# A change to a kernel

A Trainium2 kernel in raw Bass. Each change is traced through the code before it is run; then its result is given, and at the end why.

## The inputs

From the reference program:

~~~python
D_MODEL = 1024
BATCH = 1
SEQ = 512
DEPTH = 1
DEC_BATCH = 8
DEC_SEQ = 4
PAST_LEN = 2048
PAGE_SIZE = 128
HEAD_DIM = 64
RWKV_HEADS = D_MODEL // (2 * HEAD_DIM)
C_A = RWKV_HEADS * HEAD_DIM
R_DECAY = 32
R_ICLR = 32
R_GATE = 96
RW_IN = 3 * C_A + R_DECAY + R_ICLR + R_GATE
NSA_HEADS = D_MODEL // (2 * HEAD_DIM)
NSA_KV_HEADS = 2
NSA_GROUP = NSA_HEADS // NSA_KV_HEADS
C_B = NSA_HEADS * HEAD_DIM
KV_W = 2 * NSA_KV_HEADS * HEAD_DIM
CMP_LEN = 32
CMP_STRIDE = 16
CMP_RATIO = CMP_LEN // CMP_STRIDE
CMP_HIDDEN = HEAD_DIM
SEL_BLOCK = 64
N_SEL = 16
WINDOW = 512
Q_BLOCK = 64
OFF_Q = RW_IN
OFF_KVC = OFF_Q + C_B
OFF_KVS = OFF_KVC + KV_W
OFF_KVW = OFF_KVS + KV_W
OFF_NG = OFF_KVW + KV_W
OFF_MG = OFF_NG + 3 * NSA_HEADS
N_IN = OFF_MG + 2 * D_MODEL
N_GROUPS = 4
EXPERTS_PER_GROUP = 8
N_EXPERTS = N_GROUPS * EXPERTS_PER_GROUP
TOP_K = 2
D_EXPERT = D_MODEL // 2
MOE_BLOCK = 128
RMS_EPS = 1e-6
GN_EPS = 64e-5
NEG_INF = -1e30
FORCE_SCORE = 1e6
F32 = jnp.float32
~~~

The reference program's inputs, by name, type and shape:

~~~text
x_prompt: float32 [1, 512, 1024]
x_sample: float32 [8, 4, 1024]
cache_cmp_kv: float32 [1, 160, 128, 2, 2, 64]
cache_slc_kv: float32 [1, 160, 128, 2, 2, 64]
cache_win_kv: float32 [1, 8, 512, 2, 2, 64]
state_wkv: float32 [1, 8, 8, 64, 64]
state_shift: float32 [1, 8, 1696]
page_table: int32 [8, 16]
norm1: float32 [1, 1024]
w_in: float32 [1, 1024, 5048]
mu_shift: float32 [1, 1696]
w0: float32 [1, 512]
w_decay_up: float32 [1, 32, 512]
a0: float32 [1, 512]
w_iclr_up: float32 [1, 32, 512]
w_gate_up: float32 [1, 96, 512]
k_k: float32 [1, 512]
k_a: float32 [1, 512]
r_k: float32 [1, 8, 64]
ln_x_w: float32 [1, 512]
ln_x_b: float32 [1, 512]
q_norm: float32 [1, 64]
kc_norm: float32 [1, 64]
ks_norm: float32 [1, 64]
kw_norm: float32 [1, 64]
cmp_pe_k: float32 [1, 32, 64]
cmp_w1_k: float32 [1, 32, 64, 64]
cmp_b1_k: float32 [1, 64]
cmp_w2_k: float32 [1, 64, 64]
cmp_pe_v: float32 [1, 32, 64]
cmp_w1_v: float32 [1, 32, 64, 64]
cmp_b1_v: float32 [1, 64]
cmp_w2_v: float32 [1, 64, 64]
w_branch_a: float32 [1, 512, 1024]
w_branch_b: float32 [1, 512, 1024]
w_out: float32 [1, 1024, 1024]
norm2: float32 [1, 1024]
w_route_group: float32 [1, 1024, 4]
b_route_group: float32 [1, 4]
w_route_expert: float32 [1, 1024, 32]
b_route_expert: float32 [1, 32]
w_exp_gate: float32 [1, 32, 1024, 512]
w_exp_up: float32 [1, 32, 1024, 512]
w_exp_down: float32 [1, 32, 512, 1024]
~~~

## The kernel

This version passes the check below. Parts that the changes do not touch are left out, as marked.

~~~python
from contextlib import ExitStack
import concourse.bass as bass
from concourse import mybir
import numpy as np
F32 = mybir.dt.float32
F32R = mybir.dt.float32r
I32 = mybir.dt.int32
U32 = mybir.dt.uint32
ALU = mybir.AluOpType
ACT = mybir.ActivationFunctionType
AX_X = mybir.AxisListType.X
P = 128
D = 1024
KC = D // P
TPR, NB, TS = 512, 8, 4
TSM = NB * TS
T = TPR + TSM
TH = T // 2
HD = 64
RW_IN = 1696
CH = 64
NCH = TPR // CH + 1
TP = NCH * CH
LV = 5
PAGE, NPAGES, PAST = 128, 16, 2048
NKC_P = (TPR - 32) // 16 + 1
# ... lines 27 to 29 left out
NE, CAP = 32, 64
# ... lines 31 to 34 left out
RMS_EPS, GN_EPS = 1e-6, 64e-5
# ... lines 36 to 39 left out
def shape_constants():
# ... lines 41 to 51 left out
    c["eye2"] = (s == t)
    lv = []
    for l in range(1, LV + 1):
        b = 2 ** l
        lv.append((s // (2 * b) == t // (2 * b)) & (s // b % 2 == 0) & (t // b % 2 == 1))
    c["levels"] = np.concatenate(lv, 1)
# ... lines 58 to 64 stand in the diff
    b4, g, m, st = p // 32, p // 16 % 2, p // 4 % 4, p % 4
    nb = np.arange(TSM)
    new = [(nb[None, :] // TS == (4 * h + b4)[:, None]) & (nb[None, :] % TS <= st[:, None]) for h in range(2)]
    c["new_s"] = np.concatenate([np.where(x, 0.0, NEG) for x in new], 1)
    c["win_old"] = np.where(np.arange(TS)[None, :] > st[:, None], 0.0, NEG)
    c["sumheads"] = (b4[:, None] == b4[None, :]) & (g[:, None] == g[None, :]) & (st[:, None] == st[None, :])
    n = np.arange(P)[:, None] * 16
# ... lines 72 to 85 left out
    out, at, cols = {}, 0, []
# ... lines 87 to 92 left out
CONST_AT, CONSTS = shape_constants()
# ... lines 94 to 105 left out
        self.eng, self.sem, self.n = eng, sem, 0
# ... lines 107 to 114 left out
def project_inputs(nc, io, PS, sem, cst, z, scr):
    with ExitStack() as ctx:
        def t(name, shape, dt=F32):
# ... lines 118 to 135 left out
        for s, (kind, width, src) in enumerate(slabs):
# ... lines 137 to 148 left out
        FIRST = 4
# ... lines 150 to 160 left out
        root_in, root_out = sem("p1_root_in"), sem("p1_root_out")
# ... lines 162 to 177 left out
        with nc.Block() as block:
            @block.sync
            def _(sp):
# ... lines 181 to 188 left out
                for s in range(1, len(slabs)):
# ... lines 190 to 194 left out
                    kind, wd, src = slabs[s]
# ... lines 196 to 241 left out
            def _(pe):
                for i, (s, kind, a, m, b) in enumerate(units):
# ... lines 244 to 254 left out
                    if kind == "T":
                        src = xg if k < FIRST else hT
# ... lines 257 to 288 left out
            def _(act):
# ... lines 290 to 294 left out
                def root(k):
                    m, nh, lo = norm_rows(k)
                    act.wait_ge(root_in, k + 2)
                    nc.scalar.activation(ssh[m, 0:nh], ssh[m, 0:nh], ACT.Sqrt).then_inc(root_out, 1)
                act.wait_ge(zeroed, 1)
                for i, (s, kind, a, m, b) in enumerate(units):
# ... lines 301 to 309 left out
                    if a == 4:
                        rows = slice(0, P)
                        if kind == "kvwg":
                            rows = slice(0, 64)
                            nc.scalar.activation(gate[64:96, k % NEV, :], quarter_psum(i)[64:96, 0:24], ACT.Sigmoid).then_inc(gated, 1)
                        nc.scalar.activation(ev[rows, k % NEV, 0:P], quarter_psum(i)[rows], ACT.Copy).then_inc(evac_act, 1)
                    elif kind == "kvwg":
                        nc.scalar.activation(gate[0:m, k % NEV, :], unit_psum(i)[:, 256:280], ACT.Sigmoid).then_inc(gated, 1)
# ... lines 318 to 326 left out
            def _(dve):
# ... lines 328 to 331 left out
                    nc.vector.tensor_scalar(xg[:, c, :], xT[:, c, :], io["P"]("norm1", c), None, ALU.mult).then_inc(xg_ready, 1)
# ... lines 333 to 338 left out
                dve.sem_inc(root_in, 1)
                dve.wait_ge(root_out, 1)
# ... lines 341 to 353 left out
                for i, (s, kind, a, m, b) in enumerate(units):
# ... lines 355 to 371 left out
                    dve.sem_inc(root_in, 1)
                    dve.wait_ge(root_out, k + 2)
# ... lines 374 to 377 left out
def compress_weights(hold):
    def part(at, width):
        return hold[:, at:at + width]
    return (part(0, 4096).rearrange("p (k l f) -> p k l f", k=2, l=32), part(4096, 256).rearrange("p (k n) -> p k n", k=2),
            part(4352, 64).rearrange("p (k l) -> p k l", k=2), part(4416, HD))
def gate_rows(io, u, n=1):
    return io["y2_dram"].rearrange("r n -> (r n)").rearrange("(u p t) -> p u t", p=P, t=T)[:, u:u + n]
def rwkv(nc, io, PS, sem, cst, z, hold, table, scr):
    Pm = io["P"]
    with ExitStack() as ctx:
        def t(name, shape, dt=F32):
            return ctx.enter_context(nc.sbuf_tensor(name, shape, dt))
        zrk = hold[:].rearrange("p (c s) -> p c s", c=8)
        zvl = t("r_zvl", [P, 6, TP])
        r_, k_, v_ = zrk[:, 0:4, :], zrk[:, 4:8, :], zvl[:, 0:4, :]
# ... lines 393 to 395 left out
        sp2 = t("r_sp2", [P, 4, TP])
        lw, a_, L, kk = z[:, 0:4, :], z[:, 4:8, :], z[:, 8:12, :], sp2[:, :, :]
        g_ = t("r_g", [P, 4, TP])
# ... lines 399 to 401 left out
        BD = t("r_BD", [P, 4, TP])
        KD = t("r_KD", [P, 4, TP])
        E3 = t("r_E3", [P, 4, TP])
        tw, sg = E3[0:32, 0, 0:T], E3[0:96, 1, 0:T]
# ... lines 406 to 410 left out
        wc = t("r_wc", [P, 4, NCH - 1 + NB])
# ... lines 412 to 418 left out
        def part(width):
            taken[0] += width
            return scr[:, taken[0] - width:taken[0]]
        tok = [part(768).rearrange("p (k a s) -> p k a s", k=3, a=4),
               spare[:, 0:768].rearrange("p (k a s) -> p k a s", k=3, a=4)]
        spare2 = z[:, 8:14, :].rearrange("p a s -> p (a s)")
        G = [part(1024).rearrange("p (k a b s) -> p k a b s", k=2, a=4, b=2)] + [ap.rearrange("p (k a b s) -> p k a b s", k=2, a=4, b=2)
                                               for ap in (spare[:, 768:1792], spare2[:, 0:1024])]
        TB = [part(512).rearrange("p (a b s) -> p a b s", a=4, b=2)] + [ap.rearrange("p (a b s) -> p a b s", a=4, b=2)
                                              for ap in (spare[:, 1792:2304], spare2[:, 1024:1536])]
        NT = [part(4 * LV * CH).rearrange("p (a l s) -> p a l s", a=4, l=LV),
              spare2[:, 1536:1536 + 4 * LV * CH].rearrange("p (a l s) -> p a l s", a=4, l=LV)]
        X = sp2
        U0 = part(256).rearrange("p (a s) -> p a s", a=4)
        U = part(256).rearrange("p (a s) -> p a s", a=4)
        S = t("r_S", [P, 4, HD])
# ... lines 435 to 442 stand in the diff
        mixed, lora_in, lora_mm = sem("r_mixed"), sem("r_lora_in"), sem("r_lora_mm")
        lora_out, kk2_ready, kk_mm, kk_used = sem("r_lora_out"), sem("r_kk2"), sem("r_kkmm"), sem("r_kkused")
        L_ready, exps, ops_ready, e3_free = sem("r_L"), sem("r_exps"), sem("r_ops"), sem("r_e3free")
        bonus_in, bonus_mm, bonus_out = sem("r_bonus_in"), sem("r_bonus_mm"), sem("r_bonus_out")
        gram, gram_out, tok_out = sem("r_gram"), sem("r_gram_out"), sem("r_tok_out")
        x_mm, x_out = (sem("r_xa_mm"), sem("r_xb_mm")), (sem("r_xa_out"), sem("r_xb_out"))
        t_mm, t_out = (sem("r_ta_mm"), sem("r_tb_mm")), (sem("r_ta_out"), sem("r_tb_out"))
        nt_out = sem("r_nt_out")
        u0_mm, u0_out, u_mm, u_out = sem("r_u0_mm"), sem("r_u0_out"), sem("r_u_mm"), sem("r_u_out")
        y_mm, y_out, s_mm, s_out = sem("r_y_mm"), sem("r_y_out"), sem("r_s_mm"), sem("r_s_out")
        sat_mm, sat_out, exp_out, sf_mm, sf_out = (sem("r_sat_mm"), sem("r_sat_out"), sem("r_exp_out"), sem("r_sf_mm"),
                                                   sem("r_sf_out"))
        gn_ready, back_mm, back_out, oa_ready, out_dma = (sem("r_gn"), sem("r_back_mm"), sem("r_back_out"),
# ... lines 456 to 461 stand in the diff
        norm_ready, norm_mm = sem("r_norm_ready"), sem("r_norm_mm")
        x_zeroed, g1_out = sem("r_x_zeroed"), sem("r_g1_out")
        scanned = sem("r_scanned")
        pchain, mix_done = sem("r_pchain"), sem("r_mix_done")
        dchain, achain, s_init = sem("r_dchain"), sem("r_achain"), sem("r_s_init")
# ... lines 467 to 473 left out
        halves = (slice(0, 64), slice(64, 128))
# ... lines 475 to 478 left out
        psTok = PS[:, 2048:2816].rearrange("p (k a s) -> p k a s", k=3, a=4)
        psS = PS[:, 2816:3072].rearrange("p (a s) -> p a s", a=4)
        psU0 = PS[:, 3072:3328].rearrange("p (a s) -> p a s", a=4)
# ... lines 482 to 487 stand in the diff
        def late(l):
            return int(l >= EARLY)
        def steps(c, l):
            return (LV - EARLY) * c + l - EARLY + 1 if late(l) else EARLY * c + l + 1
# ... lines 492 to 503 left out
        with nc.Block() as block:
            @block.sync
            def _(sp):
# ... lines 507 to 519 left out
                sp.dma_start(S0, io["wkv_in"]).then_inc(s0_in, 16)
# ... lines 521 to 523 left out
                for g in (slice(0, HD), slice(HD, P)):
                    sp.dma_start(w1[g], io["cmp_w1"][g, :, :, g]).then_inc(cw_in, 16)
                sp.dma_start(pe2, io["cmp_pe"]).then_inc(cw_in, 16)
                sp.dma_start(w2, io["cmp_w2"]).then_inc(cw_in, 16)
# ... lines 528 to 540 stand in the diff
                link(eng.tensor_scalar(zm(cs)[:, :, 0:1], z[:, cs, 0:1], -1.0, None, ALU.mult))
                zs = z[:, cs, TPR:T].rearrange("p c (b t) -> p c b t", t=TS)
                zms = zm(cs)[:, :, TPR:T].rearrange("p c (b t) -> p c b t", t=TS)
                for c in range(n):
                    link(eng.tensor_tensor(zms[:, c, :, 1:TS], zs[:, c, :, 0:TS - 1], zs[:, c, :, 1:TS], ALU.subtract))
                link(eng.tensor_tensor(zms[:, :, :, 0], shift[:, cs], zs[:, :, :, 0], ALU.subtract))
            @block.gpsimd
            def _(pool):
                link = Chain(pool, pchain)
                G_ = nc.gpsimd
                pool.wait_ge(mixed, 2)
                link(G_.memset(v_[:, :, T:TP], 0.0))
                for tile in (BK, AR):
                    link(G_.memset(tile[:, :, :, T:TP], 0.0))
# ... lines 555 to 560 stand in the diff
                link(G_.tensor_tensor(KD[:, :, 0:T], L[:, :, 0:T], lw[:, :, 0:T], ALU.subtract))
                pool.sem_inc(L_ready, 1)
                for at, end, n in ((0, TPR, CH), (TPR, T, TS)):
                    for c in range(4):
                        l3 = L[:, c, at:end].rearrange("p (c s) -> p c s", s=n)
# ... lines 566 to 571 stand in the diff
                V = nc.vector
                def bc(ap, shape):
                    return ap.to_broadcast(shape)
                link(V.tensor_copy(lastz[:, :, 0:1], z[:, :, TPR - 1:TPR]))
                link(V.tensor_copy(lastz[:, :, 1:1 + NB], z[:, :, TPR + TS - 1:T:TS]))
                dve.sem_inc(last_rows, 1)
                dve.wait_ge(par_in, 16)
                for cs in (slice(12, 14), slice(4, 8), slice(8, 12), slice(0, 4)):
# ... lines 580 to 585 left out
                    if cs.start in (12, 0):
                        dve.sem_inc(mixed, 1)
# ... lines 588 to 593 left out
                dve.sem_inc(root_in, 1)
                dve.wait_ge(lora_out, 12)
# ... lines 596 to 599 left out
                dve.wait_ge(root_out, 1)
# ... lines 601 to 615 left out
                dve.wait_ge(exps, 1)
                link(V.scalar_tensor_tensor(out=AR[:, :, 0, 0:T], in0=kk[:, :, 0:T], scalar=-1.0, in1=KD[:, :, 0:T],
                                            op0=ALU.mult, op1=ALU.mult))
                dve.wait_ge(exps, 2)
                link(V.tensor_tensor(AR[:, :, 1, 0:T], r_[:, :, 0:T], BD[:, :, 0:T], ALU.mult))
                dve.wait_ge(exps, 3)
# ... lines 622 to 624 left out
                dve.wait_ge(exps, 5)
# ... lines 626 to 631 left out
                for c in range(4):
                    dve.wait_ge(bonus_mm, c + 1)
                    link(V.tensor_tensor(a_[:, c, 0:T], wide(c % 2), v_[:, c, 0:T], ALU.mult))
                    dve.sem_inc(bonus_out, 1)
                link(V.memset(X[:, :, 0:LV * CH], 0.0))
                dve.sem_inc(x_zeroed, 1)
                def inverse_masks(c):
# ... lines 639 to 648 left out
                    V.tensor_tensor(tb8, tb8, bc(cst["eye2"].unsqueeze(1), [P, 8, CH]), ALU.add).then_inc(gram_out, 1)
                def value_masks(c):
# ... lines 651 to 653 left out
                    V.tensor_tensor(g[:, 1], psG[:, 1], mG, ALU.mult).then_inc(g1_out, 1)
                    if n > 1:
                        mL = cst["levels"].rearrange("p (l s) -> p l s", l=LV)
                        V.tensor_tensor(NT[c % 2][:, :, 1:n], bc(g[:, 0, :, 0, :].unsqueeze(2), [P, 4, n - 1, CH]),
                                        bc(mL[:, 1:n].unsqueeze(1), [P, 4, n - 1, CH]), ALU.mult).then_inc(nt_out, 1)
                def level(c, l):
                    tb, ps = TB[c % 3], psT[late(l)]
                    dve.wait_ge(t_mm[late(l)], steps(c, l))
# ... lines 662 to 665 left out
                    V.tensor_tensor(o, o, packed(ps[:, :, 1], l), ALU.add).then_inc(t_out[late(l)], 1)
                def center(c):
                    dve.wait_ge(y_out, c + 1)
                    m = st1[:, 4 * c:4 * c + 4]
                    link(V.reduce_sum(m, Yt[:, c], AX_X))
# ... lines 671 to 677 stand in the diff
                        inverse_masks(early)
                    if 0 <= middle < NCH - 1:
                        level(middle, 2)
                    if early < NCH:
# ... lines 682 to 690 left out
                    if 0 <= middle < NCH - 1:
                        level(middle, 3)
                    if c >= 0:
                        center(c)
                    if early < NCH - 1:
# ... lines 696 to 749 stand in the diff
                    act.wait_ge(lora_mm, 3 * c + 1)
                    A(lw[:, c, 0:T], wide(3 * c), ACT.Sigmoid, bias=Pm("w0", c)).then_inc(lora_out, 1)
                    act.wait_ge(lora_mm, 3 * c + 2)
                    A(a_[:, c, 0:T], wide(3 * c + 1), ACT.Sigmoid, bias=Pm("a0", c)).then_inc(lora_out, 1)
                    act.wait_ge(lora_mm, 3 * c + 3)
                    A(g_[:, c, 0:T], wide(3 * c + 2), ACT.Copy).then_inc(lora_out, 1)
                act.wait_ge(root_in, 1)
                A(kka[0:8, 0, 0:T], kka[0:8, 0, 0:T], ACT.Sqrt).then_inc(root_out, 1)
                gate_value(4)
                act.wait_ge(L_ready, 1)
                A(KD[:, :, 0:T], KD[:, :, 0:T], ACT.Exp).then_inc(exps, 1)
                A(BD[:, :, 0:T], L[:, :, 0:T], ACT.Exp).then_inc(exps, 1)
                A(E3[:, :, 0:T], L[:, :, 0:T], ACT.Exp, scale=-1.0).then_inc(exps, 1)
                act.wait_ge(L_ready, 2)
                A(lw[:, :, 0:T], lw[:, :, 0:T], ACT.Exp).then_inc(exps, 1)
                A(wc[:, :, 0:8], L[:, :, CH - 1:TPR:CH], ACT.Exp)
                A(wc[:, :, 8:16], L[:, :, TPR + TS - 1:T:TS], ACT.Exp).then_inc(exps, 1)
                for u in range(5, NGATE):
                    gate_value(u)
                act.wait_ge(ops_ready, 1)
                act.wait_ge(x_zeroed, 1)
                def level(c, l):
# ... lines 772 to 777 stand in the diff
                        act.wait_ge(s_init, 1)
                        act.wait_ge(sat_mm, 1)
                        A(SAT[:, :, :, 0:TSM], psSAT[:, :, :, 0:TSM], ACT.Copy).then_inc(sat_out, 1)
                    if c >= 0:
                        act.wait_ge(u0_mm, c + 1)
                        A(U0[:], psU0, ACT.Copy).then_inc(u0_out, 1)
                    if 0 <= middle < NCH - 1:
                        level(middle, 2)
                    if c >= 0:
                        act.wait_ge(u_mm, c + 1)
# ... lines 788 to 793 stand in the diff
                    if 0 <= middle < NCH - 1:
                        level(middle, 3)
                    if early < NCH - 1:
                        level(early, 1)
# ... lines 798 to 807 stand in the diff
                def gates(u):
                    if u >= 2:
                        pe.wait_ge(wgate_in[u % 2], 16 * (u // 2))
                        pe.wait_ge(gate_out, u - 1)
# ... lines 812 to 819 left out
                pe.wait_ge(lora_in, 1)
                for c in range(4):
                    cs = slice(c * P, (c + 1) * P)
                    for j, (lhsT, rhs) in enumerate(((wup[0:32, cs], tw), (wup[32:64, cs], zvl[32:64, 4, 0:T]),
# ... lines 824 to 827 left out
                        if u >= 4:
                            pe.wait_ge(lora_out, u - 3)
                        mmT(u, P, lhsT, rhs).then_inc(lora_mm, 1)
                pe.wait_ge(lora_out, 9)
# ... lines 832 to 836 left out
                pe.wait_ge(lora_out, 12)
# ... lines 838 to 849 left out
                for c in range(4):
                    if c >= 2:
                        pe.wait_ge(bonus_out, c - 1)
                    mmT(c % 2, P, cst["blockones"], kka[:, c, 0:T]).then_inc(bonus_mm, 1)
                pe.wait_ge(bonus_out, 4)
# ... lines 855 to 857 left out
                def grams(c):
                    ts = slice(c * CH, (c + 1) * CH)
                    if c == NCH - 1:
                        pe.wait_ge(s0_in, 16)
                        pe.wait_ge(g1_out, c)
# ... lines 863 to 868 left out
                        last.then_inc(sat_mm, 1)
                        pe.wait_ge(sat_out, 1)
                    if c:
                        pe.wait_ge(g1_out, c)
# ... lines 873 to 876 left out
                    if c:
                        pe.wait_ge(t_out[0], steps(c - 1, 1))
                    for pr in range(4):
                        for h in halves:
                            last = M(psN[h, pr], AR[h, pr, 0, ts], BK[h, pr, 0, ts], start=True, stop=True)
                    last.then_inc(gram, 1)
# ... lines 883 to 894 stand in the diff
                        pe.wait_ge(gram_out, c + 1)
                    else:
                        pe.wait_ge(t_out[late(l - 1)], steps(c, l - 1))
                        pe.wait_ge(nt_out, c + 1)
                    if l == EARLY and c:
                        pe.wait_ge(t_out[1], steps(c - 1, LV - 1))
# ... lines 901 to 905 left out
                def level_t(c, l):
                    pe.wait_ge(x_out[late(l)], steps(c, l))
                    ps = psT[late(l)]
# ... lines 909 to 917 left out
                def solve_right(c):
                    g, tk, ts = G[c % 3], tok[c % 2], slice(c * CH, (c + 1) * CH)
                    pe.wait_ge(tok_out, c + 1)
                    pe.wait_ge(g1_out, c + 1)
                    if c:
                        pe.wait_ge(s_out, min(c, NCH - 1))
                    for pr in range(4):
# ... lines 925 to 929 left out
                        for h in halves:
                            last = M(psU0[h, pr], g[h, 1, pr, 0], tk[h, 0, pr], start=False, stop=True)
                    last.then_inc(u0_mm, 1)
                def solve(c):
                    l = last_step(c)
                    pe.wait_ge(t_out[late(l)], steps(c, l))
                    pe.wait_ge(u0_out, c + 1)
                    for pr in range(4):
# ... lines 938 to 943 stand in the diff
                    if c:
                        pe.wait_ge(y_out, c)
                    for pr in range(4):
                        for h in halves:
# ... lines 948 to 956 left out
                def state(c):
                    tk = tok[c % 2]
                    for pr in range(4):
                        for h in halves:
                            M(psS[h, pr], tk[h, 1, pr], U[h, pr], start=True, stop=False)
                        for h in halves:
                            last = M(psS[h, pr], tk[h, 2, pr], tk[h, 0, pr], start=False, stop=True)
                    last.then_inc(s_mm, 1)
                for c in range(-2, NCH):
                    early, middle = c + 2, c + 1
                    inverse = 0 <= middle < NCH - 1
                    if early < NCH:
# ... lines 969 to 980 stand in the diff
                        level_x(early, 0)
                    if c >= 0:
                        outputs(c)
                    if inverse:
                        level_x(middle, 3)
                    if early < NCH:
# ... lines 987 to 992 stand in the diff
                        level_x(early, 1)
                    if 0 <= middle < NCH:
                        token_major(middle, 1)
                    if inverse:
# ... lines 997 to 1024 stand in the diff
            pages = [eng.value_load(table[0:1, bass.ds(4 * i + ((4 * half + b) * NPAGES + j), 1)], min_val=0,
                                    max_val=pool.shape[0] - 1) for j in range(4)]
            for j, page in enumerate(pages):
                src = pool[bass.ds(page, 1)].rearrange("a p k t -> p (a k) t")
                eng.dma_start(dst(b, 4 * i + j), src).then_inc(arrived, 16)
def compress(nc, io, PS, sem, cst, hold, table, kcT_p, vc_p, kcT_s, vc_s):
    with ExitStack() as ctx:
        def t(name, shape, dt=F32):
# ... lines 1033 to 1036 left out
        cols = t("c_cols", [P, 2, 32, NKC_P + 1])
# ... lines 1038 to 1046 left out
        arrived, arrived_pool = ([sem(f"c_arrived{q}{b}") for b in range(NB)] for q in ("", "_pool"))
# ... lines 1048 to 1050 left out
        kc_mm, kc_out, root_in, root_out = sem("c_kc_mm"), sem("c_kc_out"), sem("c_root_in"), sem("c_root_out")
# ... lines 1052 to 1057 left out
        def hidden_ps(r, g):
            at = (2048 if r % 2 == 0 else 0) + 512 * g
# ... lines 1060 to 1064 left out
        def load_sequence(eng, b, first, count, landed):
# ... lines 1066 to 1068 left out
            with eng.Fori(0, 2) as i:
                pages = [eng.value_load(table[0:1, bass.ds(n * i + (b * NPAGES + first + j), 1)], min_val=0,
                                        max_val=io["cmp_pool"].shape[0] - 1) for j in range(n)]
                for j, page in enumerate(pages):
                    src = io["cmp_pool"][bass.ds(page, 1)].rearrange("a p k t -> p (a k) t")
                    dst = raw[:, b % NRAW, bass.ds(n * i + (first + j), 1)].rearrange("p a k t -> p (a k) t")
                    eng.dma_start(dst, src).then_inc(landed[b], 16)
        with nc.Block() as block:
            @block.sync
            def _(sp):
                sp.dma_start(rows[:], io["kvc"][0:TPR, :].rearrange("(i p) n -> p i n", p=P)).then_inc(rows_in, 16)
# ... lines 1080 to 1145 left out
            def _(act):
# ... lines 1147 to 1149 left out
                for kv in range(2):
                    for a in range(2):
                        src = PS[:, 512 * kv + 16 * a:512 * kv + 16 * (a + NKC_P)].rearrange("p (n l) -> p l n", l=16)
# ... lines 1153 to 1161 left out
                def root(r):
                    n = 2 * sequences(r)
                    act.wait_ge(root_in, r + 1)
                    A(ss[0:length(r), 0:n], ss[0:length(r), 0:n], ACT.Sqrt).then_inc(root_out, 1)
# ... lines 1166 to 1180 left out
            def _(dve):
# ... lines 1182 to 1193 left out
                def normalise(r):
                    nk, nb = length(r), sequences(r)
                    dve.wait_ge(kc_mm, r + 1)
                    if r:
                        dve.wait_ge(kT_mm, r)
                    ps = kc_ps(r)[0:nk, 0:nb * 256].rearrange("p (b k n) -> p b k n", b=nb, k=2)
                    link(V.tensor_copy(kraw[0:nk, 0:nb], ps))
                    dve.sem_inc(kc_out, 1)
                    k = kraw[0:nk, 0:nb, 0, :].rearrange("p b (g d) -> p b g d", g=2)
                    q = ksq[0:nk, 0:nb].rearrange("p b (g d) -> p b g d", g=2)
                    s = ss[0:nk, 0:2 * nb]
                    s3 = s.rearrange("p (b g) -> p b g", g=2)
                    link(V.tensor_tensor(q, k, k, ALU.mult))
                    link(V.reduce_sum(s3, q, AX_X))
                    link(V.tensor_scalar(s, s, 1.0 / HD, RMS_EPS, ALU.mult, ALU.add))
                    dve.sem_inc(root_in, 1)
                    dve.wait_ge(root_out, r + 1)
                    link(V.reciprocal(s, s))
                    link(V.tensor_tensor(k, k, s3.unsqueeze(3).to_broadcast([nk, nb, 2, HD]), ALU.mult))
                    gb = gain[0:nk].unsqueeze(1).unsqueeze(1).to_broadcast([nk, nb, 2, HD])
                    link(V.tensor_tensor(k, k, gb, ALU.mult))
                    if r == 0:
                        for a in range(2):
                            link(V.tensor_copy(kdup[0:nk, :, a, :], k[:, 0]))
                        link(V.tensor_copy(vc_p[0:nk, :], kraw[0:nk, 0, 1, :]))
                    else:
                        link(V.tensor_copy(vc_s[0:nk, 2 * r - 2:2 * r, :], kraw[0:nk, :, 1, :]))
                    dve.sem_inc(normed, 1)
# ... lines 1222 to 1233 left out
                    link(V.tensor_tensor(bias[half[kv], 0:1], hidden_ps(0, 0)[half[kv], NKC_P:NKC_P + 1], io["P"](name)[half[kv]],
                                         ALU.add))
# ... lines 1236 to 1248 left out
def prompt_attention(nc, io, PS, sem, cst, kcT_p, vc_p, table, kv, wkv):
    with ExitStack() as ctx:
        def t(name, shape, dt=F32):
# ... lines 1252 to 1286 left out
        with nc.Block() as block:
# ... lines 1288 to 1315 left out
            def _(pe):
                M, X = nc.tensor.matmul, nc.tensor.transpose
# ... lines 1318 to 1506 left out
    def t(name, shape, dt=F32):
# ... lines 1508 to 1514 left out
def attend_and_merge(nc, block, io, PS, sem, cst, kcT_s, vc_s, table, kv_first, wkv, sa, wk, x1, first, big, second, xe,
                     slots, toks, late, w_in, routed):
    with ExitStack() as ctx:
        def t(name, shape, dt=F32, c=ctx):
# ... lines 1519 to 1522 left out
        X = expert_set(big)
# ... lines 1524 to 1529 left out
        sg = t("m_sg", [P, 2, 2, TH])
# ... lines 1531 to 1551 left out
        sq_out, root_in, root_out, rstd_ready = sem("m_sq_out"), sem("m_root_in"), sem("m_root_out"), sem("m_rstd_ready")
# ... lines 1553 to 1574 left out
        o_mm, o_out, back_mm, back_out = sem("s_o_mm"), sem("s_o_out"), sem("s_back_mm"), sem("s_back_out")
# ... lines 1576 to 1578 left out
        GATEC, PCC, IMPC, SUMC, BACK = (3072, 3264), (3072, 3328), (3200, 3456), (3264, 3504), (3328, 3968)
# ... lines 1580 to 1663 left out
        def _(pe):
            M, X = nc.tensor.matmul, nc.tensor.transpose
# ... lines 1666 to 1711 left out
            def turn_rows(hf):
                pe.wait_ge(e_out, hf + 1)
                k = 0
                for rnd, n in enumerate(turns[hf]):
                    at = rounds_before[hf] + rnd
# ... lines 1717 to 1719 left out
                    for j in range(n):
                        if rnd == len(turns[hf]) - 1:
                            src, w = ((Es, PAST), (Ew, 512))[j]
                            last = X(PS[0:TSM, o + j * P:o + j * P + P], src[:, w:w + TSM], cst["ident"])
                        else:
                            src = Es[:, k * P:k * P + P] if k < 16 else Ew[:, (k - 16) * P:(k - 15) * P]
# ... lines 1726 to 1773 left out
            for c in range(4):
                if c >= 2:
                    pe.wait_ge(score_out, c - 1)
                at = 2560 - 512 * (c % 2)
# ... lines 1778 to 1877 left out
        def _(act):
# ... lines 1879 to 1897 left out
            for c in range(4):
                act.wait_ge(score_mm, c + 1)
                at = 2560 - 512 * (c % 2)
# ... lines 1901 to 1925 left out
            def root(p):
                act.wait_ge(root_in, p + 1)
                A(ss[:, p:p + 1], ss[:, p:p + 1], ACT.Sqrt).then_inc(root_out, 1)
# ... lines 1929 to 1952 left out
        def _(dve):
# ... lines 1954 to 2039 left out
            def rows_back(hf):
                dve.wait_ge(back_mm, hf + 1)
                src = PS[0:HD, BACK[hf]:BACK[hf] + P].rearrange("p (b c a t) -> p a c b t", b=4, c=4, a=2)
# ... lines 2043 to 2089 left out
                    V.tensor_tensor(wr[:], wr[:], io["P"]("norm2", 0, KC).unsqueeze(2).to_broadcast([P, KC, 36]),
                                    ALU.mult).then_inc(wr_ready, 1)
# ... lines 2092 to 2181 left out
    src = io[("w_exp_gate", "w_exp_up", "w_exp_down")[m]]
    return src[bass.ds(e, 1)].rearrange("a (p c) n -> p (a c n)", p=P)
def experts(nc, block, io, PS, sem, cst, wk, x1, first, big, second, xe_all, slots, toks, ids, late, w_in, routed):
    with ExitStack() as ctx:
        def t(name, shape, dt=F32):
# ... lines 2187 to 2202 left out
        y_out, idx_ready, paced, pe_paced = sem("e_y_out"), sem("e_idx_ready"), sem("e_paced"), sem("e_pe_paced")
        exp_out, oh_ready, sum_mm, hot_ready, table_mm, tables = (sem("e_exp_out"), sem("e_oh_ready"), sem("e_sum_mm"),
                                                                  sem("e_hot_ready"), sem("e_table_mm"), sem("e_tables"))
# ... lines 2206 to 2209 left out
        def part(*shape, dt=F32):
            n = int(np.prod(shape))
            taken[0] += n
            ap = scratch[:, taken[0] - n:taken[0]]
            names = " ".join("abc"[:len(shape)])
            ap = ap if dt == F32 else ap.bitcast(dt)
            return ap.rearrange(f"p ({names}) -> p {names}", **dict(zip("abc", shape)))
# ... lines 2217 to 2227 left out
        LAST = NE - 6
        rows = [min(P, T - i * P) for i in range(5)]
        top, low = slice(0, CAP), slice(CAP, 2 * CAP)
        psX = PS[:, 0:512].rearrange("p (c t) -> p c t", c=KC)
        psG, psU = PS[top, 512:1024], PS[low, 1024:1536]
# ... lines 2233 to 2308 left out
        def _(pe):
            M, X = nc.tensor.matmul, nc.tensor.transpose
# ... lines 2311 to 2510 left out
def build(nc, io):
    with ExitStack() as ctx:
        def stage(run, *args):
            own = []
            def sem(name):
                own.append(nc.alloc_semaphore(name))
                return own[-1]
# ... lines 2518 to 2520 left out
        PS = ctx.enter_context(nc.psum_tensor("PS", [P, 4096], F32))
        cst_t = ctx.enter_context(nc.sbuf_tensor("cst", [P, NCST], F32))
        par = ctx.enter_context(nc.sbuf_tensor("par", [P, NPAR], F32))
# ... lines 2524 to 2529 left out
        cst = Consts()
        io["par_sb"] = par
        io["P"] = lambda name, c=0, n=1: par[:, PAR_AT[name][0] + c:PAR_AT[name][0] + c + n]
        with ExitStack() as c2:
# ... lines 2534 to 2543 left out
            kv = c2.enter_context(nc.sbuf_tensor("kv", [P, 4, NPAGES, 2, PAGE], F32))
# ... lines 2545 to 2579 left out
    arrays, io = {}, {}
# ... lines 2581 to 2583 left out
        io[name] = nc.dram_tensor("in_" + name, a.shape, mybir.dt.from_np(a.dtype), kind="ExternalInput").ap()
    def take(name, shape):
        io[name] = nc.dram_tensor("out_" + name, shape, F32, kind="ExternalOutput").ap()
    def scratch(name, shape, dt=F32):
        io[name] = nc.dram_tensor("scratch_" + name, shape, dt, kind="Internal").ap()
# ... lines 2589 to 2648 left out
    (cp, cs), (sp, ss), (wp, ws) = rows(o["kvc"]), rows(o["kvs"]), rows(o["kvw"])
# ... lines 2650 to 2652 left out
    wkv_s = o["wkv_s"].reshape(2, HD, 4, NB, HD).transpose(3, 2, 0, 4, 1).reshape(1, NB, 8, HD, HD)
    return (o["y"][0:TPR].reshape(1, TPR, D), o["y"][TPR:].reshape(NB, TS, D), cp, sp, wp, wkv_p, sh[None, 0:1],
            cs, ss, o["win_s"].reshape(1, NB, 512, 2, 2, HD), wkv_s, sh[None, 1:])
~~~

## The check

Each version is built for the chip and then run in the instruction-level simulator with its race detector on. The run must end, and the outputs must be finite and agree with the reference within bounds. A version can fail by a data race, a semaphore race, a deadlock, NaN or inf, wrong values, a read of memory that it has not written, or a refusal by the build. The simulator fills memory that was never written with NaN and refuses most reads of bytes that still belong to an earlier tile.

## Change 1, to the kernel above

~~~diff
--- before.py
+++ after.py
@@ -58,7 +58,7 @@
     tok = np.arange(T)
     start = np.where(tok < TPR, tok % CH == 0, tok % TS == 0)
     c["restart"] = np.repeat((~start)[None, :], P, 0)
-    c["seq"] = ((p % CH)[:, None] // TS == np.arange(NB)[None, :])
+    c["seq"] = ((p % TSM)[:, None] // TS == np.arange(NB)[None, :])
     q = np.arange(4)[None, :, None] * P + p[:, None, None]
     c["cmpneg_p"] = np.where(np.arange(NKC_P)[None, None, :] * 16 + 31 <= q, 0.0, NEG).reshape(P, -1)
     c["cmp_p"] = (np.arange(NKC_P)[None, None, :] * 16 + 31 <= q).reshape(P, -1)
@@ -435,8 +435,9 @@
         Yt = part(NCH * 256).rearrange("p (c a i) -> p c a i", c=NCH, a=4)
         S0 = E3[:, :, 0:512].rearrange("p a (b i) -> p a b i", b=NB)
         SAT = t("r_SAT", [P, 4, 2, CH])
-        expd = [part(1024).rearrange("p (k b i) -> p k b i", k=2, b=NB),
-                sp2[:].rearrange("p a s -> p (a s)")[:, 0:1024].rearrange("p (k b i) -> p k b i", k=2, b=NB)]
+        pairs = [part(1024).rearrange("p (k b i) -> p k b i", k=2, b=NB),
+                 sp2[:].rearrange("p a s -> p (a s)")[:, 0:1024].rearrange("p (k b i) -> p k b i", k=2, b=NB)]
+        expd = [pairs[pr // 2][:, pr % 2] for pr in range(4)]
         ysq = part(256).rearrange("p (a i) -> p a i", a=4)
         st1, st2 = t("r_st1", [P, NCH * 4]), t("r_st2", [P, NCH * 4])
         par_in, lora_w, s0_in = sem("r_par_in"), sem("r_lora_w"), sem("r_s0_in")
@@ -456,6 +457,8 @@
                                                           sem("r_oa"), sem("r_out_dma"))
         shift_dma = sem("r_shift_dma")
         root_in, root_out = sem("r_root_in"), sem("r_root_out")
+        rs_ready, gn_pool = sem("r_rs_ready"), sem("r_gn_pool")
+        oa_terms, s0_decayed = sem("r_oa_terms"), sem("r_s0_decayed")
         lastz = t("r_lastz", [P, 14, 1 + NB])
         last_rows = sem("r_last_rows")
         tok_mm = sem("r_tok_mm")
@@ -482,6 +485,10 @@
         psU = PS[:, 3328:3584].rearrange("p (a s) -> p a s", a=4)
         psY = PS[:, 3584:3840].rearrange("p (a s) -> p a s", a=4)
         psSAT = PS[:, 0:512].rearrange("p (a b s) -> p a b s", a=4, b=2)
+        LAST = NCH - 1
+        psBack = PS[:, 0:2048].rearrange("p (j a s) -> p a j s", j=4, a=4)
+        psBackS = PS[:, 0:256].rearrange("p (a s) -> p a s", a=4)
+        psF = [PS[:, 2048 + 512 * pr:2560 + 512 * pr] for pr in range(4)]
         def levels(c):
             return LV if c < NCH - 1 else 1
         EARLY = 2
@@ -528,13 +535,17 @@
                 sp.dma_start(gain, io["kc_gain"]).then_inc(cw_in, 16)
                 sp.wait_ge(s_out, NCH - 1)
                 sp.dma_start(io["wkv_p"], S[:]).then_inc(out_dma, 16)
-                sp.wait_ge(sf_out, 4)
-                sp.dma_start(io["wkv_s"], S0).then_inc(out_dma, 16)
-                sp.wait_ge(oa_ready, 4)
-                sp.dma_start(io["oa_dram"], BD[:, :, 0:T]).then_inc(out_dma, 16)
+                sp.wait_ge(oa_ready, 2)
+                sp.dma_start(io["oa_dram"][:, :, 0:TPR], BD[:, :, 0:TPR]).then_inc(out_dma, 16)
+                for pr in range(4):
+                    sp.wait_ge(sf_out, pr + 1)
+                    sp.dma_start(io["wkv_s"][:, pr], S0[:, pr]).then_inc(out_dma, 16)
+                    if pr == 2:
+                        sp.wait_ge(oa_ready, 3)
+                        sp.dma_start(io["oa_dram"][:, :, TPR:T], BD[:, :, TPR:T]).then_inc(out_dma, 16)
                 sp.wait_ge(shift_dma, 16)
                 sp.wait_ge(cw_in, 96)
-                sp.wait_ge(out_dma, 48)
+                sp.wait_ge(out_dma, 16 * 7)
             def shift_rows(eng, link, cs):
                 n = cs.stop - cs.start
                 link(eng.tensor_tensor(zm(cs)[:, :, 1:TPR], z[:, cs, 0:TPR - 1], z[:, cs, 1:TPR], ALU.subtract))
@@ -555,6 +566,7 @@
                 for tile in (BD, KD):
                     link(G_.memset(tile[:, :, T:TP], 0.0))
                 link(G_.memset(SAT[:], 0.0))
+                link(G_.tensor_copy(SAT[:, :, 0, TSM:CH], v_[:, :, TPR:T]))
                 link(G_.memset(S[:], 0.0))
                 pool.sem_inc(s_init, 1)
                 pool.wait_ge(scanned, 1)
@@ -566,6 +578,22 @@
                         link(G_.tensor_tensor(lw[:, c, at:end].rearrange("p (c s) -> p c s", s=n),
                                               l3[:, :, n - 1:n].to_broadcast([P, (end - at) // n, n]), l3, ALU.subtract))
                 pool.sem_inc(L_ready, 1)
+                pool.wait_ge(bonus_out, 4)
+                pool.wait_ge(lora_out, 12)
+                for c in range(4):
+                    link(G_.tensor_scalar(a_[:, c, 0:T], a_[:, c, 0:T], Pm("ln_b", c), None, ALU.add))
+                    link(G_.tensor_tensor(a_[:, c, 0:T], a_[:, c, 0:T], g_[:, c, 0:T], ALU.mult))
+                    link(G_.tensor_scalar(g_[:, c, 0:T], g_[:, c, 0:T], Pm("ln_w", c), None, ALU.mult))
+                pool.sem_inc(oa_terms, 1)
+                for c in range(LAST - 1):
+                    if c == LAST - 2:
+                        pool.wait_ge(sat_mm, 1)
+                        pool.wait_ge(exps, 5)
+                        link(G_.tensor_tensor(S0, S0, wc[:, :, 8:16].unsqueeze(3).to_broadcast([P, 4, NB, HD]), ALU.mult))
+                        pool.sem_inc(s0_decayed, 1)
+                    pool.wait_ge(rs_ready, c + 1)
+                    G_.tensor_tensor(Yt[:, c], Yt[:, c], st2[:, 4 * c:4 * c + 4].unsqueeze(2).to_broadcast([P, 4, HD]),
+                                     ALU.mult).then_inc(gn_pool, 1)
             @block.vector
             def _(dve):
                 link = Chain(dve, dchain)
@@ -671,7 +699,23 @@
                     link(V.tensor_scalar(m, m, 1.0 / HD, None, ALU.mult))
                     link(V.tensor_tensor(Yt[:, c], Yt[:, c], bc(m.unsqueeze(2), [P, 4, HD]), ALU.subtract))
                     link(V.tensor_tensor(ysq[:], Yt[:, c], Yt[:, c], ALU.mult))
-                    link(V.reduce_sum(st2[:, 4 * c:4 * c + 4], ysq[:], AX_X))
+                    d = st2[:, 4 * c:4 * c + 4]
+                    link(V.reduce_sum(d, ysq[:], AX_X))
+                    link(V.tensor_scalar(d, d, 1.0 / HD, GN_EPS, ALU.mult, ALU.add))
+                    dve.sem_inc(root_in, 1)
+                def inverse_root(c):
+                    d = st2[:, 4 * c:4 * c + 4]
+                    dve.wait_ge(root_out, c + 2)
+                    link(V.reciprocal(d, d))
+                def normalise(c):
+                    link(V.tensor_tensor(Yt[:, c], Yt[:, c], bc(st2[:, 4 * c:4 * c + 4].unsqueeze(2), [P, 4, HD]), ALU.mult))
+                    dve.sem_inc(gn_ready, 1)
+                def finish(cols, ps):
+                    o, g = BD[:, :, cols], g_[:, :, cols]
+                    if len(ps.shape) == 4:
+                        o, g = (ap.rearrange("p a (j s) -> p a j s", s=2 * CH) for ap in (o, g))
+                    link(V.tensor_tensor(o, ps, g, ALU.mult))
+                    V.tensor_tensor(BD[:, :, cols], BD[:, :, cols], a_[:, :, cols], ALU.add).then_inc(oa_ready, 1)
                 for c in range(-2, NCH - 1):
                     early, middle = c + 2, c + 1
                     if early < NCH:
@@ -696,54 +740,49 @@
                         level(early, 1)
                     if 0 <= middle < NCH - 1:
                         level(middle, 4)
+                    if c >= 1:
+                        inverse_root(c - 1)
+                        dve.sem_inc(rs_ready, 1)
                     if c >= 0:
                         dve.wait_ge(s_out, c + 1)
+                dve.wait_ge(oa_terms, 1)
+                dve.wait_ge(tok_mm, 3 * NCH - 1)
+                dve.wait_ge(back_mm, 4)
+                finish(slice(0, 256), psBack[:, :, 0:2])
                 dve.wait_ge(u_out, NCH)
                 seq = bc(cst["seq"].unsqueeze(2), [P, NB, HD])
-                def spread(pr):
-                    e = expd[pr % 2]
-                    if pr >= 2:
-                        dve.wait_ge(sf_mm, pr - 1)
-                    V.tensor_tensor(e[:, 0], bc(U[:, pr, :].unsqueeze(1), [P, NB, HD]), seq, ALU.mult)
-                    link(V.tensor_tensor(e[:, 1], bc(tok[(NCH - 1) % 2][:, 0, pr, :].unsqueeze(1), [P, NB, HD]), seq, ALU.mult))
-                    dve.sem_inc(exp_out, 1)
-                spread(0)
-                link(V.tensor_tensor(S0, S0, bc(wc[:, :, 8:16].unsqueeze(3), [P, 4, NB, HD]), ALU.mult))
                 for pr in range(4):
-                    if pr < 3:
-                        spread(pr + 1)
+                    V.tensor_tensor(expd[pr], bc(U[:, pr, :].unsqueeze(1), [P, NB, HD]), seq, ALU.mult).then_inc(exp_out, 1)
+                inverse_root(LAST - 1)
+                normalise(LAST - 1)
+                center(LAST)
+                dve.wait_ge(back_mm, 8)
+                finish(slice(256, TPR), psBack[:, :, 2:4])
+                inverse_root(LAST)
+                normalise(LAST)
+                dve.wait_ge(s0_decayed, 1)
+                for pr in range(4):
                     dve.wait_ge(sf_mm, pr + 1)
-                    V.tensor_tensor(S0[:, pr], S0[:, pr], PS[:, 512 * (pr % 2):512 * (pr % 2) + 512].rearrange(
-                        "p (b i) -> p b i", b=NB), ALU.add).then_inc(sf_out, 1)
-                center(NCH - 1)
-                Yf = Yt[:].rearrange("p c a i -> p (c a) i")
-                link(V.tensor_scalar(st2[:], st2[:], 1.0 / HD, GN_EPS, ALU.mult, ALU.add))
-                dve.sem_inc(root_in, 1)
-                dve.wait_ge(root_out, 2)
-                link(V.reciprocal(st2[:], st2[:]))
-                link(V.tensor_tensor(Yf, Yf, bc(st2[:].unsqueeze(2), [P, NCH * 4, HD]), ALU.mult))
-                dve.sem_inc(gn_ready, 1)
-                for pr in range(4):
-                    dve.wait_ge(back_mm, pr + 1)
-                    link(V.tensor_scalar(BD[:, pr, 0:T], PS[:, pr * 1024:pr * 1024 + T], Pm("ln_w", pr), Pm("ln_b", pr),
-                                         ALU.mult, ALU.add))
-                    link(V.tensor_tensor(BD[:, pr, 0:T], BD[:, pr, 0:T], a_[:, pr, 0:T], ALU.add))
-                    V.tensor_tensor(BD[:, pr, 0:T], BD[:, pr, 0:T], g_[:, pr, 0:T], ALU.mult).then_inc(oa_ready, 1)
+                    V.tensor_tensor(S0[:, pr], S0[:, pr], psF[pr].rearrange("p (b i) -> p b i", b=NB), ALU.add).then_inc(sf_out, 1)
+                    if pr == 2:
+                        dve.wait_ge(back_mm, 9)
+                        finish(slice(TPR, T), psBackS[:, :, 0:TSM])
             @block.scalar
             def _(act):
                 link = Chain(act, achain)
                 A = nc.scalar.activation
-                act.wait_ge(mixed, 1)
-                link(A(tw, zvl[0:32, 4, 0:T], ACT.Tanh))
-                link(A(sg, zvl[0:96, 5, 0:T], ACT.Sigmoid))
-                act.sem_inc(lora_in, 1)
                 def gate_value(u):
                     if u:
                         act.wait_ge(gate_in, u)
                     if u >= 2:
                         act.wait_ge(gate_st[u % 2], 16 * (u // 2))
                     A(two(gate[:, u % 2]), gate_ps(u), ACT.Sigmoid).then_inc(gate_out, 1)
-                for u in range(4):
+                gate_value(0)
+                act.wait_ge(mixed, 1)
+                link(A(tw, zvl[0:32, 4, 0:T], ACT.Tanh))
+                link(A(sg, zvl[0:96, 5, 0:T], ACT.Sigmoid))
+                act.sem_inc(lora_in, 1)
+                for u in range(1, 4):
                     gate_value(u)
                 act.wait_ge(mixed, 2)
                 for c in range(4):
@@ -772,6 +811,10 @@
                     k = late(l)
                     act.wait_ge(x_mm[k], steps(c, l))
                     A(parity(X[:, :, xl(l)], l, 0), packed(psX[k], l), ACT.Copy).then_inc(x_out[k], 1)
+                def root(c):
+                    d = st2[:, 4 * c:4 * c + 4]
+                    act.wait_ge(root_in, c + 2)
+                    A(d, d, ACT.Sqrt).then_inc(root_out, 1)
                 for c in range(-2, NCH):
                     early, middle = c + 2, c + 1
                     if early == NCH - 1:
@@ -788,6 +831,8 @@
                         A(U[:], psU, ACT.Copy).then_inc(u_out, 1)
                     if early < NCH:
                         level(early, 0)
+                    if c >= 1:
+                        root(c - 1)
                     if c >= 0:
                         act.wait_ge(y_mm, c + 1)
                         A(Yt[:, c], psY, ACT.Copy).then_inc(y_out, 1)
@@ -798,10 +843,9 @@
                     if 0 <= middle < NCH - 1:
                         level(middle, 4)
                     if 0 <= middle < NCH:
-                        act.wait_ge(tok_mm, 3 * (middle + 1))
+                        act.wait_ge(tok_mm, 3 * (middle + 1) - int(middle == LAST))
                         A(tok[middle % 2], psTok, ACT.Copy).then_inc(tok_out, 1)
-                act.wait_ge(root_in, 2)
-                A(st2[:], st2[:], ACT.Sqrt).then_inc(root_out, 1)
+                root(LAST)
             @block.tensor
             def _(pe):
                 M = nc.tensor.matmul
@@ -883,12 +927,16 @@
                 def token_major(c, k3):
                     if c:
                         pe.wait_ge(tok_out, c)
-                    if k3 == 2 and c >= 1:
+                    if c >= 1 and k3 == (1 if c == LAST else 2):
                         pe.wait_ge(s_out, c)
                     for pr in range(4):
                         for h in halves:
-                            last = M(psTok[h, k3, pr], (v_, BD, KD)[k3][h, pr, c * CH:(c + 1) * CH],
-                                     cst["eye2"][h, :], start=True, stop=True)
+                            if c == LAST and k3 == 1:
+                                for at, src in ((h.start, BD), (h.start + TSM, KD)):
+                                    last = M(psTok[at:at + TSM, 1, pr], src[h, pr, TPR:T], cst["eye2"][h, :], start=True, stop=True)
+                            else:
+                                last = M(psTok[h, k3, pr], (v_, BD, KD)[k3][h, pr, c * CH:(c + 1) * CH],
+                                         cst["eye2"][h, :], start=True, stop=True)
                     last.then_inc(tok_mm, 1)
                 def level_x(c, l):
                     if l == 0:
@@ -938,6 +986,12 @@
                         for h in halves:
                             last = M(psU[h, pr], TB[c % 3][h, pr, 1], U0[h, pr], start=True, stop=True)
                     last.then_inc(u_mm, 1)
+                def back(c):
+                    for pr in range(4):
+                        for h in halves:
+                            out = psBackS[h, pr] if c == LAST else psBack[h, pr, c // 2, c % 2 * CH:c % 2 * CH + CH]
+                            last = M(out, Yt[h, c, pr], cst["eye2"][h, :], start=True, stop=True)
+                    last.then_inc(back_mm, 1)
                 def outputs(c):
                     g, tk, ts = G[c % 3], tok[c % 2], slice(c * CH, (c + 1) * CH)
                     pe.wait_ge(u_out, c + 1)
@@ -969,12 +1023,26 @@
                         grams(early)
                     if c >= 0:
                         solve_right(c)
+                    if c == LAST:
+                        pe.wait_ge(gn_pool, 5)
+                        back(4)
                     if inverse:
                         level_x(middle, 2)
                     if 0 <= middle < NCH:
                         token_major(middle, 0)
                     if c >= 0:
                         solve(c)
+                    if c == LAST - 1:
+                        pe.wait_ge(g1_out, NCH)
+                        pe.wait_ge(gram_out, NCH)
+                        pe.wait_ge(t_out[0], steps(LAST, 0))
+                        pe.wait_ge(t_out[1], steps(LAST - 1, LV - 1))
+                        pe.wait_ge(gn_pool, 2)
+                        back(0)
+                        back(1)
+                    if c == LAST:
+                        pe.wait_ge(gn_pool, 6)
+                        back(5)
                     if inverse:
                         level_t(middle, 2)
                     if early < NCH:
@@ -987,6 +1055,10 @@
                         level_t(early, 0)
                     if 0 <= c < NCH - 1:
                         state(c)
+                    if c == LAST - 1:
+                        pe.wait_ge(gn_pool, 4)
+                        back(2)
+                        back(3)
                     if inverse:
                         level_t(middle, 3)
                     if early < NCH - 1:
@@ -997,28 +1069,27 @@
                         level_x(middle, 4)
                     if early < NCH - 1:
                         level_t(early, 1)
-                    if 0 <= middle < NCH:
+                    if 0 <= middle < LAST:
                         token_major(middle, 2)
                     if inverse:
                         level_t(middle, 4)
-                tk = tok[(NCH - 1) % 2]
-                for pr in range(4):
+                def final_state(pr):
                     pe.wait_ge(exp_out, pr + 1)
-                    if pr >= 2:
-                        pe.wait_ge(sf_out, pr - 1)
                     for h in halves:
-                        o = 512 * (pr % 2)
-                        M(PS[h, o:o + 512], tk[h, 1, pr], expd[pr % 2][h, 0], start=True, stop=False)
-                        last = M(PS[h, o:o + 512], tk[h, 2, pr], expd[pr % 2][h, 1], start=False, stop=True)
+                        last = M(psF[pr][h], tok[LAST % 2][h, 1, pr], expd[pr][h], start=True, stop=True)
                     last.then_inc(sf_mm, 1)
+                pe.wait_ge(gn_pool, 7)
+                back(6)
+                final_state(0)
                 pe.wait_ge(gn_ready, 1)
-                pe.wait_ge(sf_out, 4)
-                for pr in range(4):
-                    for c in range(NCH):
-                        for h in halves:
-                            o = pr * 1024 + c * CH
-                            last = M(PS[h, o:o + CH], Yt[h, c, pr], cst["eye2"][h, :], start=True, stop=True)
-                    last.then_inc(back_mm, 1)
+                back(7)
+                for pr in range(1, 3):
+                    final_state(pr)
+                pe.wait_ge(y_out, NCH)
+                final_state(3)
+                pe.wait_ge(gn_ready, 2)
+                pe.wait_ge(oa_ready, 1)
+                back(LAST)
 def load_pages(eng, table, dst, pool, half, arrived, seqs=range(4), groups=(0, NPAGES // 4)):
     for b in seqs:
         with eng.Fori(*groups) as i:
~~~

### Trace

**Step 1. Hunks in order.**
- `seq`: modulus 64 becomes 32.
- `expd`: same 2 × 1024 columns, viewed as four 512-wide buffers.
- New semaphores `rs_ready`, `gn_pool`, `oa_terms`, `s0_decayed`.
- `psBack` is banks 0-3, `psBackS` is bank 0 columns 0:256, `psF` is banks 4-7.
- sync: `wkv_s` and `oa_dram` are split; `out_dma` target is 112.
- gpsimd: `v_` copied into `SAT`; `a_`/`g_` terms; `S0` decay; `Yt` scaling for seven chunks.
- vector: variance root per chunk, `finish`, new tail.
- scalar: `gate_value(0)` moved up, `root(c)`, `tok_mm` count for the last chunk.
- tensor: stacked last `token_major`, `back`, `final_state`.

**Step 2. Is the stacked final state the same sum?** Before, it was tok[1]·U plus tok[2]·V. Now `SAT[:, :, 0, 32:64]` holds `v_[:, :, 512:544]`, and ACT overwrites only `0:TSM`. `AR` and `BK` are zero over T:TP, so padded tokens gain nothing from the grams, and the inverse factor is identity there. Rows 32..63 of each half of U become v. The lines feeding SAT into `psU0` are left out; v has the [channel, token] layout that SAT's own columns have. `psTok[at:at+TSM, 1, pr]` puts BD at rows 0..31 and KD at 32..63. With `p % 32 // 4` the mask selects sequence b for both row groups. One 64-row product gives both terms. The zero padded columns of `BK` keep the v rows out of the outputs of the 32 real tokens.

**Step 3. Are the new SAT bytes ordered?** Pool waits `mixed >= 2`, after the v slice (8:12) is mixed, and the copy follows the memset through `link`. `s_init` comes after it; ACT waits on that before its SAT copy, and PE waits `sat_out`. Closed.

**Step 4. Token-major counts.** Chunks 0..7 give 24 increments and chunk 8 gives two: 26. ACT waits 3·9−1 = 26, DVE waits 3·9−1 = 26. The unwritten k=2 plane of `psTok` holds chunk 7 values, finite and no longer consumed by `final_state`. The ACT copy still reads bank 5, where `psS` lies at 2816:3072. `token_major(8, 1)` waits `s_out >= 8`, so that copy follows the evacuation of `psS`. `state(7)` is issued earlier in the same trip, so the wait can be met. Output partitions start at 0, 32, 64, 96, which are column tile starts in the Trainium skill's tensor engine page, with K = 64 at 0 or 64.

**Step 5. Root handshakes.** `root_in` is 1 after the kk root, then `center(c)` raises it to c+2. ACT `root(c)` waits c+2 and raises `root_out` to c+2, as `inverse_root(c)` expects. First trip: `center(0)` at c=0, `root(0)` at ACT c=1, `inverse_root(0)` at DVE c=1. Last: `center(8)` gives 10, `root(8)` after the loop, `inverse_root(8)` waits 10. `rs_ready` rises for c=1..7, seven times; Pool's loop runs c=0..6 and needs 7. Nothing is left over.

**Step 6. Can PE block on Pool?** At c=7 `back(0)` needs `gn_pool >= 2`, hence `rs_ready` 2 from DVE c=2. `back(2)`, `back(3)` need 4. At c=8 the needs are 5 and 6; `rs_ready` 6 comes at the end of DVE c=6. Pool's c=6 trip waits `sat_mm`, issued by PE at c=6 in `grams(8)`, and `exps` 5, before the loop. `gn_pool` 7 needs DVE c=7, which needs `y_out` 8, from `outputs(7)`, not behind it. No cycle.

**Step 7. Do banks 0-3 still have users at c=7?** At c=7 `early` is 9 and `inverse` is false, so no level work remains. `g1_out` 9, `gram_out` 9, `t_out[0]` steps(8,0)=17 and `t_out[1]` steps(7,4) cover the DVE reads; ACT's `x_out` precedes the matmuls those answer; `sat_out` was waited. The exact offsets of psG, psN, psX and psT are left out, but every evacuation of them is behind these waits.

**Step 8. Bank pairs in the tail.** The Trainium skill makes two engines in one bank × quadrant an error. DVE `finish(0:256)` reads banks 0,1 after `back_mm` 4, while PE writes 2, 3 or higher. `back(8)` rewrites bank 0 only after `oa_ready` 1. `final_state` 0..3 writes banks 4..7: the tok copy is covered by `tok_out` 9, psS by `s_out` 8, psU0/psU by `u0_out` and `exp_out` (behind `u_out` 9), and psY by `y_out` 9. DVE reads `psF[pr]` after `sf_mm`.

**Step 9. Tail deadlock?** DVE: `back_mm` 4, then `u_out` 9, then four `exp_out`, `normalise(7)` (`gn_ready` 1), `center(8)`, `back_mm` 8. PE: `back(6)`, `final_state(0)` on `exp_out` 1, `gn_ready` 1, `back(7)`. That meets 8. DVE then raises `gn_ready` 2, waits `s0_decayed`, and after pr=2 waits `back_mm` 9. PE's `back(8)` needs `final_state(3)`, `y_out` 9, `gn_ready` 2 and `oa_ready` 1, all earlier. It resolves.

**Step 10. Arithmetic and reuse.** Pool forms a' = (bonus + ln_b)·g, then g' = g·ln_w, linked, after `bonus_out` 4 and `lora_out` 12. `finish` gives y·g' + a', equal to the old ((y·ln_w + ln_b) + bonus)·g. DVE waits `oa_terms`. BD is overwritten after `tok_mm` 26, its last PE reader. `S0` is decayed after `sat_mm`, its PE reader, with `wc[8:16]` under `exps` 5. `psBack` j is a bank and s=128 holds two chunks, matching the BD view. Pool touches SBUF only.

**Step 11. `gate_value(0)` moved ahead of `mixed`.** What fills `gate_ps(0)`? Unit u waits `gate_in >= u` and unit 0 waits nothing, so unit 0 is not counted there. The old `mixed` 1 comes from DVE, and no printed wait connects it to PE. The producing line is left out; the printed counts suggest an earlier stage. PE's `gates(2)` only gets its `gate_out` 1 sooner.

**Step 12. DMAs.** One `wkv_p`, two `oa_dram`, four `wkv_s`: 7 × 16 = 112. `oa_ready` 2 and 3 cover the two column ranges, and each `sf_out` covers its own `S0[:, pr]`.

**Step 13. Weighing.** No printed line shows a fault. The riskiest new access is `back` into banks 0-3 while the scan finishes, closed by the four waits before `back(0)`. The unseen producer of `gate_ps(0)` is the remaining doubt. The forecast is a pass.

Verdict before the run: it passes the check (chance of passing: 85 in 100).

### Result

The version passed the check. It also gave the right result on a Trainium2 chip.

## Why change 1 passed

A near version failed with a data race:

~~~text
PsumBankConflict: PSUM bank conflict (core 0): DVE READ(PS) and the earlier PE WRITE(PS) both use PSUM bank 0, partitions 0-31, and nothing orders them: the earlier instruction is PE instruction #2627 and engine DVE is only synchronized with PE instructions through #2610.
Prior Instruction I-4576 :  PE Matmult wait:S[r_gn_pool]>=5 out=[dt.float32@PS_set+256:[[4096, 64], [1, 64]]] in=[dt.float32@cst_set+1339:[[3034, 64], [1, 64]], dt.float32@scr_set+5120:[[7680, 64], [1, 64]]] start_tensor_calc=True stop_tensor_calc=True tile_size=(64, 64) tile_position=(0, 0) 
[cut]
~~~

From that version to this one (the hunks that bear on the fault; one other is left out):

~~~diff
--- before.py
+++ after.py
@@ -487,5 +487,5 @@
         psSAT = PS[:, 0:512].rearrange("p (a b s) -> p a b s", a=4, b=2)
         LAST = NCH - 1
-        psBack = PS[:, 0:2048].rearrange("p (a s) -> p a s", a=4)
+        psBack = PS[:, 0:2048].rearrange("p (j a s) -> p a j s", j=4, a=4)
         psBackS = PS[:, 0:256].rearrange("p (a s) -> p a s", a=4)
         psF = [PS[:, 2048 + 512 * pr:2560 + 512 * pr] for pr in range(4)]
@@ -711,5 +712,8 @@
                     dve.sem_inc(gn_ready, 1)
                 def finish(cols, ps):
-                    link(V.tensor_tensor(BD[:, :, cols], ps, g_[:, :, cols], ALU.mult))
+                    o, g = BD[:, :, cols], g_[:, :, cols]
+                    if len(ps.shape) == 4:
+                        o, g = (ap.rearrange("p a (j s) -> p a j s", s=2 * CH) for ap in (o, g))
+                    link(V.tensor_tensor(o, ps, g, ALU.mult))
                     V.tensor_tensor(BD[:, :, cols], BD[:, :, cols], a_[:, :, cols], ALU.add).then_inc(oa_ready, 1)
                 for c in range(-2, NCH - 1):
@@ -745,5 +749,5 @@
                 dve.wait_ge(tok_mm, 3 * NCH - 1)
                 dve.wait_ge(back_mm, 4)
-                finish(slice(0, 256), psBack[:, :, 0:256])
+                finish(slice(0, 256), psBack[:, :, 0:2])
                 dve.wait_ge(u_out, NCH)
                 seq = bc(cst["seq"].unsqueeze(2), [P, NB, HD])
@@ -754,5 +758,5 @@
                 center(LAST)
                 dve.wait_ge(back_mm, 8)
-                finish(slice(256, TPR), psBack[:, :, 256:TPR])
+                finish(slice(256, TPR), psBack[:, :, 2:4])
                 inverse_root(LAST)
                 normalise(LAST)
@@ -981,14 +985,10 @@
                     for pr in range(4):
                         for h in halves:
-                            last = M(psU[h, pr], TB[c % 3][h, pr, 1], U0[h, pr], start=True, stop=(c < LAST))
-                        if c == LAST:
-                            for h in halves:
-                                low = slice(h.start + TSM, h.start + 2 * TSM)
-                                last = M(psU[low, pr], v_[h, pr, TPR:T], cst["eye2"][h, :], start=False, stop=True)
+                            last = M(psU[h, pr], TB[c % 3][h, pr, 1], U0[h, pr], start=True, stop=True)
                     last.then_inc(u_mm, 1)
                 def back(c):
                     for pr in range(4):
                         for h in halves:
-                            out = psBackS[h, pr] if c == LAST else psBack[h, pr, c * CH:(c + 1) * CH]
+                            out = psBackS[h, pr] if c == LAST else psBack[h, pr, c // 2, c % 2 * CH:c % 2 * CH + CH]
                             last = M(out, Yt[h, c, pr], cst["eye2"][h, :], start=True, stop=True)
                     last.then_inc(back_mm, 1)
~~~

The place where it could most easily break is the first `finish`. DVE starts reading `back` results after `back_mm` 4, and no wait orders PE's `back(4)` to `back(6)` against that read (`back(7)` waits for `gn_ready` 1, which DVE raises later).

In the near version `psBack` was `"p (a s) -> p a s"`, so each pair had one bank with the chunks side by side in it. `finish(slice(0, 256), ...)` then read columns 0:256 of all four banks. `back(4)` wrote columns 4·64 = 256 to 320 of the same banks. The message shows that write: wait `S[r_gn_pool]>=5`, `out=` at PS+256, bank 0, partitions 0-31. The DVE instruction is cut; it is likely the multiply in `finish`. Disjoint columns do not help. The rule is in the message and in the Trainium skill's PSUM page: two engines in one bank and quadrant need an order.

Now `"p (j a s) -> p a j s"` with `psBack[h, pr, c // 2, ...]` puts chunks 2j and 2j+1 of all four pairs in bank j (4 × 128 = 512 columns). The first `finish` reads `psBack[:, :, 0:2]`, banks 0 and 1, complete at `back_mm` 4; later `back` calls write banks 2 and 3, which are read after `back_mm` 8. `back(LAST)` returns to bank 0 only after `pe.wait_ge(oa_ready, 1)`.

The trace in hindsight. The forecast was right. Step 8 decided it: "reads banks 0,1 after `back_mm` 4, while PE writes 2, 3 or higher", with `oa_ready` 1 guarding the return to bank 0. Recounted: `tok_mm` 26, `root_out` 10, seven `rs_ready`, eight `back_mm` before the last, `steps(8,0)` 17 and `out_dma` 112 all hold. Step 13 ranks the scan's last users of banks 0-3 as the main risk, while the near run broke on the `finish` pair. Steps 2, 7 and 11 rested on left-out lines (the SAT product, the psG/psN/psX/psT offsets, the producer of `gate_ps(0)`). The passing run on the test's inputs settles those doubts for this version.

To carry over. When one engine starts draining PSUM results before another has written them all, check that the layout puts the early and late results in different banks. Disjoint columns of one bank still conflict.
